# A change to a kernel

A Trainium2 kernel in raw Bass. Each change is traced through the code before it is run; then its result is given, and at the end why.

## The inputs

From the reference program:

~~~python
D_MODEL = 1024
BATCH = 1
SEQ = 2048
DEPTH = 1
DEC_BATCH = 8
DEC_SEQ = 1
PAST_LEN = 2048
PAGE_SIZE = 128
N_HEADS = 8
QK_NOPE = 128
QK_ROPE = 64
V_DIM = 128
Q_RANK = 256
KV_RANK = 128
ATT_WIDTH = N_HEADS * V_DIM
SOFTMAX_SCALE = (QK_NOPE + QK_ROPE) ** -0.5
ROPE_BASE = 10000.0
Q_BLOCK = 128
NEG_INF = -1e30
POOL_WINDOWS = (2, 4, 8, 16)
N_POOL_GROUPS = 4
POOL_GROUP_DIM = 128
POOL_WIDTH = N_POOL_GROUPS * POOL_GROUP_DIM
POOL_HIST = 15
EPS = 1e-6
OFF_KV = Q_RANK
OFF_KR = OFF_KV + KV_RANK
OFF_ZA = OFF_KR + QK_ROPE
OFF_UP = OFF_ZA + ATT_WIDTH
OFF_ZP = OFF_UP + POOL_WIDTH
OFF_GA = OFF_ZP + POOL_WIDTH
OFF_GP = OFF_GA + D_MODEL
IN_COLS = OFF_GP + D_MODEL
SPLIT_POINTS = (OFF_KV, OFF_KR, OFF_ZA, OFF_UP, OFF_ZP, OFF_GA, OFF_GP)
kernel_name = "mla_pool_gated_hybrid_step"
_drawn_inputs = setup_inputs
def setup_inputs(seed: int = 0) -> dict:
    key = jax.random.key(seed)
    ks = jax.random.split(key, 24)
    n_pages = PAST_LEN // PAGE_SIZE
    n_used = DEC_BATCH * n_pages
    n_phys = n_used + n_used // 4
    def nrm(k, shape, scale):
        return jax.random.normal(k, shape, dtype=jnp.float32) * scale
    def gain(k, shape):
        return 1.0 + 0.05 * jax.random.normal(k, shape, dtype=jnp.float32)
    page_table = jax.random.permutation(ks[0], n_phys)[:n_used].reshape(DEC_BATCH, n_pages).astype(jnp.int32)
    return {
        "x_prompt": nrm(ks[1], (BATCH, SEQ, D_MODEL), 1.0),
        "x_sample": nrm(ks[2], (DEC_BATCH, DEC_SEQ, D_MODEL), 1.0),
        "cache_ckv": nrm(ks[3], (DEPTH, n_phys, PAGE_SIZE, KV_RANK), 1.0),
        "cache_krope": nrm(ks[4], (DEPTH, n_phys, PAGE_SIZE, QK_ROPE), 1.0),
        "state_pool": nrm(ks[5], (DEPTH, DEC_BATCH, POOL_HIST, POOL_WIDTH), 1.0),
        "page_table": page_table,
        "g_pre": gain(ks[6], (DEPTH, D_MODEL)),
        "w_in": nrm(ks[7], (DEPTH, D_MODEL, IN_COLS), D_MODEL ** -0.5),
        "g_q": gain(ks[8], (DEPTH, Q_RANK)),
        "w_uq": nrm(ks[9], (DEPTH, Q_RANK, N_HEADS * (QK_NOPE + QK_ROPE)), Q_RANK ** -0.5),
        "g_kv": gain(ks[10], (DEPTH, KV_RANK)),
        "w_uk": nrm(ks[11], (DEPTH, KV_RANK, N_HEADS, QK_NOPE), KV_RANK ** -0.5),
        "w_uv": nrm(ks[12], (DEPTH, KV_RANK, N_HEADS, V_DIM), KV_RANK ** -0.5),
        "w_o_att": nrm(ks[13], (DEPTH, ATT_WIDTH, D_MODEL), ATT_WIDTH ** -0.5),
        "w_pool": nrm(ks[14], (DEPTH, N_POOL_GROUPS, POOL_GROUP_DIM, POOL_GROUP_DIM), POOL_GROUP_DIM ** -0.5),
        "pool_scale": gain(ks[15], (DEPTH, POOL_WIDTH)),
        "w_o_pool": nrm(ks[16], (DEPTH, POOL_WIDTH, D_MODEL), POOL_WIDTH ** -0.5),
        "w_out": nrm(ks[17], (DEPTH, D_MODEL, D_MODEL), D_MODEL ** -0.5),
        "g_final": gain(ks[18], (D_MODEL,)),
    }
def setup_inputs(seed=0):
    import zlib
    import numpy as np
    out = dict(_drawn_inputs(seed))
    spreads = {}
    factors = {'cache_ckv': 5.279, 'cache_krope': 8.0, 'g_q': 8.0, 'pool_scale': 4.223}
    for name, (base, spread) in spreads.items():
        noise = np.random.default_rng([zlib.crc32(name.encode()), seed]).standard_normal(out[name].shape)
        drawn = base * np.exp(spread * noise) if base else spread * noise
        out[name] = __import__('jax').numpy.asarray(drawn.astype(out[name].dtype))
    for name, factor in factors.items():
        out[name] = (out[name] * factor).astype(out[name].dtype)
    return out
~~~

## The kernel

This version passes the check below. Parts that the changes do not touch are left out, as marked.

~~~python
from contextlib import ExitStack
import numpy as np
import concourse.bass as bass
from concourse import mybir
f32 = mybir.dt.float32
f32r = mybir.dt.float32r
i32 = mybir.dt.int32
ALU = mybir.AluOpType
ACT = mybir.ActivationFunctionType
AX = mybir.AxisListType
P = 128
D = 1024
KD = D // P
SEQ = 2048
NDEC = 8
NH = 8
NOPE = 128
ROPE = 64
R = 128
QR = 256
KQ = QR // P
PAST = 2048
PAGE = 128
NPAGES = PAST // PAGE
# ... lines 25 to 29 left out
SCALE = float((NOPE + ROPE) ** -0.5)
NEG = -1e30
PT = SEQ // P
NT = PT + 1
ROWS = NT * P
LAT = QR + R + ROPE
ABS = NH * R
QROPE = NH * ROPE
# ... lines 38 to 43 stand in the diff
NC = -(-(SEQ + NDEC) // T)
TOK = NC * T
SUB = T // 4
TAIL = 23
LAST = SEQ - (NC - 1) * T
def split(e, low, source, high):
    return e.tensor_tensor(low, source, high.bitcast(f32), ALU.subtract)
# ... lines 51 to 55 left out
    for sem, value in waits:
# ... lines 57 to 64 left out
    for sem, value in counts:
# ... lines 66 to 75 left out
def project(nc, io, keep):
    with ExitStack() as ctx:
        def sb(name, shape, dt=f32):
            return ctx.enter_context(nc.sbuf_tensor("a_" + name, shape, dt))
        def sem(name):
            return ctx.enter_context(nc.semaphore("a_" + name))
# ... lines 82 to 91 left out
        half = sb("half", [P, 2])
# ... lines 93 to 127 left out
        q_ok, qabs_ok, qrot_ok = sem("q_ok"), sem("qabs_ok"), sem("qrot_ok")
# ... lines 129 to 133 left out
        def steps(e, step, columns=lambda: None, prepare=lambda: None):
# ... lines 135 to 146 left out
        def _(sp):
# ... lines 148 to 155 left out
            def step(i, pre, new, mid, old):
                if new:
# ... lines 158 to 160 left out
                    sp.dma_start(io["ht"][:, :, bass.ds(n * P, P)], hf[:, :, :]).then_inc(h_out, 16)
# ... lines 162 to 168 left out
                if new:
                    wait_all(sp, first_in, FIRST,
                             (ckv_ok, n + 1))
                    sp.dma_start(io["ckv"][bass.ds(n * P, P), :], norm[:, C0:K0]).then_inc(ckv_out, 16)
                    wait_all(sp, first_in, FIRST,
                             (kr_ok, n + 1))
                    sp.dma_start(io["krope"][bass.ds(n * P, P), :], norm[:, K0:K0 + ROPE]).then_inc(kr_out, 16)
            steps(sp, step)
            for s in (h_out, q_out, ckv_out, kr_out):
                sp.wait_ge(s, 16 * NT)
            sp.wait_ge(x_in, 16 * NT + 16)
        @block.gpsimd
        def _(pool):
            pool.memset(half[:, :], -0.5).then_inc(half_ok, 1)
            pool.wait_ge(half_ok, 1)
            pool.wait_ge(first_in, FIRST)
            def step(i, pre, new, mid, old):
                if pre:
# ... lines 187 to 189 left out
                    pool.tensor_scalar(x_var, x_ss, 1.0 / D, EPS, ALU.mult, ALU.add).then_inc(var_ok, 1)
                    wait(pool, var_ok, i + 1)
                    pool.tensor_tensor(x_rinv, x_var, half[:, 0:1], ALU.pow).then_inc(x_rinv_ok, 1)
                if new:
# ... lines 194 to 199 left out
                    pool.tensor_scalar(l_var[:, 1:2], l_ss[:, 1:2], 1.0 / R, EPS, ALU.mult, ALU.add).then_inc(lvar_ok, 1)
                    wait(pool, lvar_ok, n + 1)
                    pool.tensor_tensor(l_rinv, l_var, half[:, :], ALU.pow).then_inc(rinv_ok, 1)
# ... lines 203 to 206 left out
                    pool.tensor_tensor(ksin[:, :], lat[:, K0:K0 + ROPE], tile_sin, ALU.mult).then_inc(ksq_ok, 1)
# ... lines 208 to 211 left out
                    pool.tensor_tensor(norm[:, K0 + H2:K0 + ROPE], kcos[:, H2:ROPE], ksin[:, 0:H2],
                                       ALU.add).then_inc(kro_ok, 1)
                    wait_all(pool, const_in, CONSTS,
                             (kro_ok, n + 1))
                    pool.tensor_copy(norm[:, K0 + ROPE:K0 + 2 * ROPE], norm[:, K0:K0 + ROPE]).then_inc(kr_ok, 1)
            steps(pool, step)
        @block.scalar
        def _(act):
# ... lines 220 to 223 left out
            def columns():
                act.wait_ge(wlat_in, 16)
                for half in range(2):
                    act.activation(wlat[:, 0, 4 * half:4 * half + 4, :], wlat_f[:, 4 * half:4 * half + 4, :],
                                   ACT.Copy).then_inc(wq_hi, 1)
            def step(i, pre, new, mid, old):
                if pre:
# ... lines 231 to 236 left out
                    act.dma_start(x[:, bass.ds((i + 1) % 2, 1), :], io["x"][bass.ds(following * P, P), :]).then_inc(x_in, 16)
                if mid:
                    m = i - 2
                    wait(act, nt_ok, m + 1)
                    act.activation(qt[:, 0, :, :], ps_norm[:, 0:QR], ACT.Copy).then_inc(nt_hi, 1)
                    act.activation(kt[:, bass.ds(m, 1), 0:2, :].rearrange("p a b t -> p (a b t)"),
                                   ps_norm[:, QR:512], ACT.Copy).then_inc(nt_hi, 1)
                if old:
                    o = i - 3
                    wait(act, q_out, 16 * o)
                    for a in range(2):
                        wait(act, qt_ok, 3 * o + 1 + a)
                        act.activation(qout[:, 4 * a:4 * a + 4, :], ps_q[a][:, :], ACT.Copy).then_inc(qout_a, 1)
                if new:
# ... lines 251 to 254 left out
                    act.activation(lat[:, :], ps_lat[:, 0:LAT], ACT.Copy).then_inc(lat_sb, 1)
# ... lines 256 to 258 left out
                if pre:
                    wait(act, h_out, 16 * i)
                    wait(act, ht_ok, i)
                    for a in range(2):
                        wait(act, xt_ok, 2 * i + 1 + a)
                        act.activation(hf[:, 4 * a:4 * a + 4, :], ps_x[a][:, :], ACT.Copy).then_inc(hf_ok, 1)
# ... lines 265 to 275 left out
        def _(dve):
            def columns():
                for half in range(2):
                    dve.wait_ge(wq_hi, half + 1)
                    at = slice(4 * half, 4 * half + 4)
# ... lines 281 to 287 left out
            def prepare():
# ... lines 289 to 297 left out
                split(dve, wq[:, 1, :, :], wq_f[:, :, :], wq[:, 0, :, :]).then_inc(weights_ok, 1)
            def step(i, pre, new, mid, old):
                if mid:
# ... lines 301 to 304 left out
                    split(dve, kt[:, bass.ds(m, 1), 2:4, :].rearrange("p a b t -> p (a b t)"), ps_norm[:, QR:512],
                          kt[:, bass.ds(m, 1), 0:2, :].rearrange("p a b t -> p (a b t)")).then_inc(nt_lo, 1)
                if pre:
                    wait(dve, x_rinv_ok, i + 1)
                    wait(dve, xt_ok, 2 * i)
                    dve.scalar_tensor_tensor(out=h[:, :], in0=x[:, bass.ds(i % 2, 1), :].rearrange("p a d -> p (a d)"),
                                             scalar=x_rinv, in1=gpre[:, :], op0=ALU.mult, op1=ALU.mult).then_inc(h_ok, 1)
# ... lines 312 to 316 left out
                if pre:
# ... lines 318 to 321 left out
                    split(dve, ht[:, 1, :, :], hf[:, :, :], ht[:, 0, :, :]).then_inc(ht_ok, 1)
                if new:
# ... lines 324 to 327 left out
                    dve.scalar_tensor_tensor(out=norm[:, C0:K0], in0=lat[:, C0:K0], scalar=l_rinv[:, 1:2],
                                             in1=gkv[:, :], op0=ALU.mult, op1=ALU.mult).then_inc(ckv_ok, 1)
# ... lines 330 to 335 left out
                if mid:
                    tile_cos = cos[:, bass.ds(m, 1), :].to_broadcast([P, NH, ROPE])
                    tile_sin = sin[:, bass.ds(m, 1), :].to_broadcast([P, NH, ROPE])
                    wait(dve, q_ok, 3 * m + 3)
# ... lines 340 to 342 left out
                    dve.tensor_tensor(qsin[:, :, :], q_rope, tile_sin, ALU.mult).then_inc(qcos_ok, 1)
                    wait(dve, qcos_ok, m + 1)
                    dve.tensor_tensor(qrot[:, :, 0:H2], qcos[:, :, 0:H2], qsin[:, :, H2:ROPE], ALU.subtract)
                    dve.tensor_tensor(qrot[:, :, H2:ROPE], qcos[:, :, H2:ROPE], qsin[:, :, 0:H2], ALU.add).then_inc(qrot_ok, 1)
            steps(dve, step, columns, prepare)
        @block.tensor
        def _(pe):
# ... lines 350 to 359 left out
            def step(i, pre, new, mid, old):
# ... lines 361 to 398 left out
                if mid:
# ... lines 400 to 402 left out
                    for group, columns in ((0, QROPE), (1, QROPE + 512), (2, 0)):
# ... lines 404 to 407 left out
                        three_products(pe, ps_q[group][:, :], lambda a, k: qt[:, a, k, :],
                                       lambda b, k: wq[:, b, k, columns:columns + 512], KQ).then_inc(q_ok, 1)
            steps(pe, step, prepare=prepare)
def attend_orders():
    units = PT * NGRP
# ... lines 413 to 439 left out
    def needs(step):
# ... lines 441 to 475 left out
        if kind == "H":
            out = [("T", u, *at)]
# ... lines 478 to 480 left out
        return [("H", u, *at)]
    done, orders = {}, {e: [] for e in queues}
    now = {e: 0.0 for e in queues}
    while any(q for e in queues for q in queues[e]):
        engine = min((e for e in queues if any(queues[e])), key=lambda e: now[e])
        ready, later = None, []
        for queue in queues[engine]:
            if queue:
# ... lines 489 to 491 left out
                at = max(times, default=-1.0) + 0.1
                if at <= now[engine]:
                    ready = queue
                    break
                later.append(at)
        if ready is None:
            others = [now[e] for e in queues if e != engine and any(queues[e])]
            now[engine] = min(later + [max(now[engine], min(others, default=0.0)) + 0.05])
            continue
        step = ready.pop(0)
        now[engine] += takes(step)
# ... lines 503 to 509 stand in the diff
        def sem(name):
            return ctx.enter_context(nc.semaphore("b_" + name))
        ident, kt, kv, mask = keep["ident"], keep["kt"], keep["kv"], keep["mask"]
        ps = [ctx.enter_context(nc.psum_tensor(f"b_ps{n}", [P, 512], f32)) for n in range(8)]
# ... lines 514 to 523 left out
        both = sb("both", [P, 2 * HG])
        inverse = sb("inverse", [P, 2 * HG])
        q_in = [sem("q_in0"), sem("q_in1")]
        q_hi, q_half, q_ok = sem("q_hi"), sem("q_half"), sem("q_ok")
        s_ok, s_sb, bias_ok, exp_ok, inv_ok, p_ok = (
            sem("s_ok"), sem("s_sb"), sem("bias_ok"), sem("exp_ok"), sem("inv_ok"), sem("p_ok"))
# ... lines 530 to 535 stand in the diff
        for kind in "STVEP":
            for n, step in enumerate(x for order in orders.values() for x in order if x[0] == kind):
                number[step] = n
        parts = lambda u: -(-(u // NGRP + 1) // PART)
        tiles = lambda u: u // NGRP + 1
# ... lines 541 to 543 left out
        block = ctx.enter_context(nc.Block())
        @block.sync
        def _(sp):
            def load_q(u):
                i, g = u // NGRP, u % NGRP
                if u >= 2:
                    sp.wait_ge(q_hi, 2 * (u - 1))
                    sp.wait_ge(q_ok, u - 1)
                at = 2 * HG
                sp.dma_start(qf[u % 2][:, 0, :, :], io["q"][i, :, HG * g:HG * g + HG, :]).then_inc(q_in[u % 2], 16)
                for half in range(2):
                    pairs = io["q"][i, ROPE * half:ROPE * half + ROPE, at + 2 * g:at + 2 * g + 2, :]
                    for copy in range(2):
                        sp.dma_start(qf[u % 2][ROPE * copy:ROPE * copy + ROPE, 1, half:HG:2, :],
                                     pairs).then_inc(q_in[u % 2], 16)
# ... lines 559 to 564 stand in the diff
                sp.wait_ge(o_out[n], 16 * units // 2)
        @block.gpsimd
        def _(pool):
            for u in range(units):
                pool.wait_ge(q_in[u % 2], 80 * (u // 2 + 1))
                pool.wait_ge(q_hi, 2 * (u + 1))
                if u >= 1:
                    pool.wait_ge(q_ok, u)
                split(pool, qs[u % 2][:, 1, :, :], qf[u % 2][:, 0, :, :], qs[u % 2][:, 0, :, :]).then_inc(q_half, 1)
# ... lines 574 to 579 stand in the diff
                kind, u = step[:2]
                if kind == "Q":
                    act.wait_ge(q_in[u % 2], 80 * (u // 2 + 1))
                    if u >= 2:
                        act.wait_ge(s_ok, number["S", u - 2, HG - 1, chunks(u - 2) - 1] + 1)
# ... lines 585 to 590 stand in the diff
                    act.wait_ge(bias_ok, HG * u + h + 1)
                    act.activation(sp_[row][:, keys], sp_[row][:, keys], ACT.Exp, bias=bias[:, row:row + 1],
                                   scale=SCALE, accum_out=total[:, row, part:part + 1]).then_inc(exp_ok, 1)
                elif kind == "H":
                    n = number["T", u, step[2]]
# ... lines 596 to 598 left out
                    act.activation(pt[n % NPT][:, 0, :], ps_t[n % NTB][:, :], ACT.Copy).then_inc(pt_hi, 1)
                elif kind == "O":
                    i, g = u // NGRP, u % NGRP
                    act.wait_ge(v_ok, last_product(u))
                    if u >= 2:
                        act.wait_ge(o_out[u % 2], 16 * (u // 2))
                    act.activation(ol[u % 2][:, :], ps_o[u % 2][:, :], ACT.Copy).then_inc(ol_ok, 1)
                    act.wait_ge(ol_ok, u + 1)
                    act.dma_start(io["olat"][:, HG * g:HG * g + HG, i * P:i * P + P],
# ... lines 608 to 613 stand in the diff
                if kind == "C":
                    _, _, h, c = step
                    row = (u % 2) * HG + h
                    n = number["S", u, h, c]
                    keys = min(4, tiles(u) - 4 * c) * P
                    dve.wait_ge(s_ok, n + 1)
                    if u >= 2 and c == 0:
                        dve.wait_ge(t_ok, last_turn(u - 2))
                        dve.wait_ge(exp_ok, number["E", u - 2, h, parts(u - 2) - 1] + 1)
                    out, inp = sp_[row][:, 512 * c:512 * c + keys], ps_s[n % NS][:, 0:keys]
                    if c == chunks(u) - 1:
                        dve.tensor_tensor_reduce(out=out, in0=inp, in1=mask[:, 512 - keys:512], scale=1.0,
                                                 scalar=3 * NEG, op0=ALU.add, op1=ALU.max,
                                                 accum_out=top[:, row, c:c + 1]).then_inc(s_sb, 1)
                    else:
                        dve.tensor_scalar(out, inp, 1.0, None, ALU.mult, ALU.max,
                                          accum_out=top[:, row, c:c + 1]).then_inc(s_sb, 1)
                elif kind == "B":
# ... lines 632 to 634 left out
                    dve.tensor_scalar(low[:, row, 0:chunks(u)], top[:, row, 0:chunks(u)], -SCALE, None, ALU.mult,
                                      ALU.min, accum_out=bias[:, row:row + 1]).then_inc(bias_ok, 1)
                elif kind == "I":
                    h = step[2]
                    row = (u % 2) * HG + h
                    dve.wait_ge(exp_ok, number["E", u, h, parts(u) - 1] + 1)
                    whole = total[:, row, 0:1]
                    if parts(u) == 2:
                        whole = both[:, row:row + 1]
                        dve.tensor_tensor(whole, total[:, row, 0:1], total[:, row, 1:2], ALU.add).then_inc(sum_ok, 1)
# ... lines 645 to 650 stand in the diff
                    dve.wait_ge(inv_ok, HG * u + h + 1)
                    dve.tensor_scalar(sp_[row][:, keys], sp_[row][:, keys], inverse[:, row:row + 1], None,
                                      ALU.mult).then_inc(p_ok, 1)
                elif kind == "L":
                    n = number["T", u, step[2]]
                    dve.wait_ge(pt_hi, n + 1)
                    split(dve, pt[n % NPT][:, 1, :], ps_t[n % NTB][:, :], pt[n % NPT][:, 0, :]).then_inc(pt_ok, 1)
        @block.tensor
        def _(pe):
            for step in orders["PE"]:
                u = step[1]
                if step[0] == "S":
# ... lines 663 to 665 left out
                    if h == 0 and c == 0:
                        pe.wait_ge(q_ok, u + 1)
# ... lines 668 to 685 left out
                elif step[0] == "V":
                    j, n = step[2], number[step]
                    pe.wait_ge(pt_ok, n + 1)
                    if j == 0 and u >= 2:
                        pe.wait_ge(ol_ok, u - 1)
                    for k, (a, b) in enumerate(((0, 0), (0, 1), (1, 0))):
# ... lines 692 to 698 stand in the diff
        def sem(name):
            return ctx.enter_context(nc.semaphore("c_" + name))
# ... lines 701 to 722 stand in the diff
        sc = sb("sc", [SH, PAST + NDEC])
        pt = sb("pt", [P, RUN, SH])
        ptn = sb("ptn", [NDEC, SH])
        o = sb("o", [NH, NDEC, R])
        top = sb("top", [SH, 5])
        low = sb("low", [SH, 5])
# ... lines 729 to 738 stand in the diff
        o_sb, o_turned = sem("o_sb"), sem("o_turned")
        pt_turned, pt_ok, o_ok, olat_ok, olat_out = (
            sem("pt_turned"), sem("pt_ok"), sem("o_ok"), sem("olat_ok"), sem("olat_out"))
# ... lines 742 to 756 stand in the diff
            sp.dma_start(io["olat"][:, :, SEQ:TOK], olat[:, :, :]).then_inc(olat_out, 16)
# ... lines 758 to 775 stand in the diff
                    act.wait_ge(s_ok, n - 1)
                act.activation(ckeys[n % 2][:, 0, :, :], ps_c[n % 2][:, :], ACT.Copy).then_inc(keys_hi, 1)
                act.activation(rkeys[n % 2][:, 0, :, :], ps_r[n % 2][:, 0:2 * P], ACT.Copy).then_inc(keys_hi, 1)
            act.wait_ge(bias_ok, 1)
            act.activation(sc[:, :], sc[:, :], ACT.Exp, bias=bias, scale=SCALE, accum_out=total).then_inc(exp_ok, 1)
            act.wait_ge(pt_turned, 1)
            act.activation(pt[:, 0:RUN // 2, :], bank[0][:, :], ACT.Copy).then_inc(pt_ok, 1)
            act.wait_ge(pt_turned, 3)
            act.activation(ptn[:, :], ps_new[0:NDEC, 0:SH], ACT.Copy).then_inc(pt_ok, 1)
            for n in range(2):
                act.wait_ge(o_ok, n + 1)
                act.activation(o[:, 4 * n:4 * n + 4, :], ps_s[n][0:NH, :], ACT.Copy).then_inc(o_sb, 1)
            act.wait_ge(o_turned, 1)
            act.activation(olat[:, :, 0:NDEC].rearrange("p h s -> p s h"),
# ... lines 790 to 812 stand in the diff
                dve.wait_ge(keys_hi, 2 * n + 2)
                split(dve, rkeys[n % 2][:, 1, :, :], ps_r[n % 2][:, 0:2 * P], rkeys[n % 2][:, 0, :, :]).then_inc(keys_ok, 1)
            dve.wait_ge(new_in, 32)
            dve.wait_ge(new_ok, 1)
            dve.tensor_tensor_reduce(out=sc[:, PAST:PAST + NDEC], in0=ps_new[0:SH, 0:NDEC], in1=own[:, :], scale=1.0,
                                     scalar=3 * NEG, op0=ALU.add, op1=ALU.max, accum_out=top[:, 4:5])
            for c in range(4):
                dve.wait_ge(s_ok, STEPS - 3 + c)
                dve.tensor_scalar(sc[:, 512 * c:512 * c + 512], ps_s[c][0:SH, :], 1.0, None, ALU.mult, ALU.max,
                                  accum_out=top[:, c:c + 1]).then_inc(s_sb, 1)
            dve.wait_ge(s_sb, 4)
            dve.tensor_scalar(low[:, :], top[:, :], -SCALE, None, ALU.mult, ALU.min, accum_out=bias).then_inc(bias_ok, 1)
# ... lines 825 to 827 left out
            dve.tensor_scalar(sc[:, :], sc[:, :], inverse, None, ALU.mult).then_inc(p_ok, 1)
            dve.wait_ge(pt_turned, 2)
            dve.tensor_scalar(pt[:, RUN // 2:RUN, :], bank[1][:, :], 1.0, None, ALU.mult).then_inc(pt_ok, 1)
        @block.tensor
        def _(pe):
            def scores(n):
                s, c = n // 4, n % 4
                at = slice(s * SH, s * SH + SH)
                pe.wait_ge(keys_ok, n + 1)
                for k, (a, b) in enumerate(PARTS):
                    pe.matmul(ps_s[c][0:SH, :], qp[:, a, 0, at], ckeys[n % 2][:, b, :, :],
                              start=s == 0 and k == 0, stop=False)
                for half in range(2):
                    for k, (a, b) in enumerate(PARTS):
                        mm = pe.matmul(ps_s[c][0:SH, :].rearrange("q (t a k) -> q t a k", t=2, a=2)[:, :, half, :],
# ... lines 843 to 845 left out
            for n in range(STEPS):
                s, c = n // 4, n % 4
                if c == 0:
                    pe.wait_ge(cache_in[s], 32)
# ... lines 850 to 853 left out
                for j in range(2):
                    at = 4 * c + 2 * j
# ... lines 856 to 858 left out
                if n == 1:
                    pe.wait_ge(q_ok, 2)
# ... lines 861 to 871 left out
            for part_ in range(2):
                for j in range(RUN // 2):
                    at = (part_ * RUN // 2 + j) * P
                    mm = pe.transpose(bank[part_][:, j * SH:j * SH + SH], sc[:, at:at + P], ident[0:SH, 0:SH])
                mm.then_inc(pt_turned, 1)
            pe.transpose(ps_new[0:NDEC, 0:SH], sc[:, PAST:PAST + NDEC], ident[0:SH, 0:SH]).then_inc(pt_turned, 1)
            pe.wait_ge(pt_ok, 3)
            pe.wait_ge(new_in, 32)
            for s in range(NDEC):
                at = slice(s * NH, s * NH + NH)
# ... lines 882 to 912 left out
def merge(nc, io):
    with ExitStack() as ctx:
        def sb(name, shape, dt=f32):
            return ctx.enter_context(nc.sbuf_tensor("d_" + name, shape, dt))
        def sem(name):
            return ctx.enter_context(nc.semaphore("d_" + name))
# ... lines 919 to 952 left out
        half = sb("half", [SUB, 1])
# ... lines 954 to 998 left out
        def _(sp):
# ... lines 1000 to 1005 left out
            def load_latent(c, h):
                sp.dma_start(olf[h % 2][:, :], io["olat"][:, h, bass.ds(c * T, T)]).then_inc(ol_in[h % 2], 16)
# ... lines 1008 to 1158 left out
        def _(pool):
# ... lines 1160 to 1163 left out
            def rms(count, s):
                wait_all(pool, const_in, CONSTS, (ss_ok, count + 1))
                pool.tensor_scalar(fstat[:, s, 1:2], fstat[:, s, 0:1], 1.0 / D, EPS, ALU.mult, ALU.add).then_inc(fvar_ok, 1)
                wait_all(pool, const_in, CONSTS, (fvar_ok, count + 1))
                pool.tensor_tensor(fstat[:, s, 2:3], fstat[:, s, 1:2], half[:, :], ALU.pow).then_inc(rinv_ok, 1)
            with pool.Fori(0, NC) as c:
# ... lines 1170 to 1174 left out
                for g in range(NG):
# ... lines 1176 to 1192 left out
                    pool.tensor_tensor(sums[:, d], t2[:, :], t3[:, :], ALU.add).then_inc(sum_ok, 1)
# ... lines 1194 to 1201 left out
        def _(dve):
            def weights_low(c, k):
                wait_all(dve, const_in, CONSTS, (w_hi, c * NW + k + 1))
                split(dve, wr[k % 2][:, 1, :, :], ws[k % 4][:, :, :], wr[k % 2][:, 0, :, :]).then_inc(w_ok, 1)
# ... lines 1206 to 1209 left out
            for n in range(2):
                dve.wait_ge(h_hi, n + 1)
                split(dve, ht[:, 1, 2 * n:2 * n + 2, :], hf[n][:, :, :], ht[:, 0, 2 * n:2 * n + 2, :]).then_inc(h_ok, 1)
            for n in range(2):
                dve.wait_ge(w_hi, n + 1)
                split(dve, wr[n][:, 1, :, :], ws[n][:, :, :], wr[n][:, 0, :, :]).then_inc(w_ok, 1)
# ... lines 1216 to 1231 left out
            with dve.Fori(0, NC) as c:
                def add_output(n):
                    wait_all(dve, const_in, CONSTS, (xt_ok, c * KD + n + 1), (x_in, c * 16 + 16))
                    dve.tensor_tensor(y[:, :, n * P:n * P + P], y[:, :, n * P:n * P + P],
                                      bank[xt_bank(n)][0:SUB, :].rearrange("p (s d) -> p s d", s=4),
                                      ALU.add).then_inc(y_add, 1)
                for k, (kind, n) in enumerate(ORDER):
# ... lines 1239 to 1244 left out
                    if k in LATENT_SPLIT:
                        h = LATENT_SPLIT.index(k)
                        wait_all(dve, const_in, CONSTS, (ol_hi, c * NH + h + 1))
                        split(dve, ols[h % 2][:, 1, :], olf[h % 2][:, :], ols[h % 2][:, 0, :]).then_inc(ol_ok, 1)
                    if k in POOL_GATE:
# ... lines 1250 to 1252 left out
                        dve.scalar_tensor_tensor(gated_pool[:, :], bank[pm_bank(g)][:, 0:T], pscale[:, g:g + 1],
                                                 zs[:, g, :], ALU.mult, ALU.mult).then_inc(gated_p, 1)
                    if k - 1 in [AT["ZA", h] for h in range(NH)]:
                        h = k - 1 - AT["ZA", 0]
                        wait_all(dve, const_in, CONSTS, (gated_hi, c * NH + h + 1))
                        split(dve, gat[:, 1, h, :], gated[:, :], gat[:, 0, h, :]).then_inc(gated_lo, 1)
                    if kind in ("ZP", "ZA"):
                        z = n if kind == "ZP" else NG + n
                        wait_all(dve, const_in, CONSTS, (sig_ok, c * (NG + NH) + z + 1))
                        dve.tensor_tensor(zs[:, zslot(kind, n), :], product, sig[:, :], ALU.mult).then_inc(silu_ok, 1)
                    if kind == "ZA":
                        wait_all(dve, const_in, CONSTS, (silu_ok, c * (NG + NH) + z + 1),
                                 *([(gated_lo, c * NH + n)] if n else []))
                        dve.tensor_tensor(gated[:, :], bank[o_bank(n)][:, 0:T], zs[:, zslot(kind, n), :],
                                          ALU.mult).then_inc(gated_ok, 1)
                    if kind == "OA":
                        wait_all(dve, const_in, CONSTS, (sa_ok, c * KD + n + 1))
                        dve.tensor_tensor(ya[n % 2][:, :], product, sig[:, :], ALU.mult).then_inc(ya_ok, 1)
                    if kind == "OP":
                        wait_all(dve, const_in, CONSTS, (sp_ok, c * KD + n + 2))
                        for a in range(2):
                            dve.tensor_tensor(gate_p[a][:, :], bank[6 + a][:, 0:T], gate_p[a][:, :],
                                              ALU.mult).then_inc(yp_ok, 1)
                        for a in range(2):
                            wait_all(dve, const_in, CONSTS, (yp_ok, c * KD + n + a + 1), (ya_ok, c * KD + n + a + 1))
                            dve.tensor_tensor(ya[a][:, :], ya[a][:, :], gate_p[a][:, :], ALU.add).then_inc(m_ok, 1)
                        for a in range(2):
                            wait_all(dve, const_in, CONSTS, (m_hi, c * KD + n + a + 1), (m_ok, c * KD + n + a + 1))
                            split(dve, mrg[:, 1, n + a, :], ya[a][:, :], mrg[:, 0, n + a, :]).then_inc(m_lo, 1)
# ... lines 1282 to 1290 left out
                    if k in POOLED_SPLIT:
                        g = POOLED_SPLIT.index(k)
                        wait_all(dve, const_in, CONSTS, (pl_hi, c * NG + g + 1))
                        split(dve, pool2[:, 1, :], pooled[:, :], pool2[:, 0, :]).then_inc(pl_ok, 1)
                    if k in POOL_GATE_SPLIT:
                        g = POOL_GATE_SPLIT.index(k)
                        wait_all(dve, const_in, CONSTS, (gp_hi, c * NG + g + 1))
                        split(dve, gpl[:, 1, g, :], gated_pool[:, :], gpl[:, 0, g, :]).then_inc(gp_lo, 1)
# ... lines 1299 to 1301 left out
                    if k in FINAL:
                        s = FINAL.index(k)
                        wait_all(dve, const_in, CONSTS, (rinv_ok, c * 4 + s + 1))
                        dve.scalar_tensor_tensor(y[:, s, :], y[:, s, :], fstat[:, s, 2:3], gfin[:, :], ALU.mult,
                                                 ALU.mult).then_inc(y_ok, 1)
                add_output(KD - 2)
                add_output(KD - 1)
            for s in range(4):
                dve.wait_ge(rinv_ok, NC * 4 + s + 1)
                dve.scalar_tensor_tensor(y[:, s, :], y[:, s, :], fstat[:, s, 2:3], gfin[:, :], ALU.mult,
                                         ALU.mult).then_inc(y_ok, 1)
        @block.tensor
        def _(pe):
# ... lines 1315 to 1322 left out
            with pe.Fori(0, NC) as c:
                for k, (kind, n) in enumerate(ORDER):
# ... lines 1325 to 1350 left out
                    else:
                        moving = {"OA": gat, "WO": mrg}.get(kind, ht)
                        done = 0
                        if kind == "WO" and n == 0:
                            done = KD - 2
                            three_products(pe, bank[out_bank(kind, n)][:, 0:T], lambda part, j: w[:, part, j, :],
                                           lambda part, j: moving[:, part, j, :], done, last=False)
                            pe.wait_ge(m_lo, c * KD + KD)
                        mm = three_products(pe, bank[out_bank(kind, n)][:, 0:T],
                                            lambda part, j: w[:, part, done + j, :],
                                            lambda part, j: moving[:, part, done + j, :], KD - done, first=done == 0)
# ... lines 1362 to 1370 left out
def finish(outs):
    y = outs["y"][T:]
    tail = outs["u_tail"].transpose(2, 1, 0).reshape(TAIL, NG * P)
    state = np.concatenate([outs["hist_out"], tail[HIST:, None, :]], axis=1)
# ... lines 1375 to 1377 left out
def build(nc, io):
    with ExitStack() as ctx:
        def sb(name, shape, dt=f32):
            return ctx.enter_context(nc.sbuf_tensor(name, shape, dt))
        keep = {
            "ident": sb("ident", [P, P]),
            "mask": sb("mask", [P, 512]),
            "kt": sb("kt", [P, NT, 4, P], f32r),
# ... lines 1386 to 1393 stand in the diff
          "pages", "page_part", "own", "cache_ckv", "cache_krope")
OUTPUTS = {"ckv": (ROWS, R), "krope": (ROWS, ROPE), "y": ((NC + 1) * T, D), "u_tail": (P, NG, TAIL),
           "hist_out": (NDEC, HIST - 1, NG * P)}
SCRATCH = {"olat": (P, NH, TOK), "ht": (P, KD, ROWS), "q": (NT, P, NH + NH // 2, P)}
def laid_out(x_prompt, x_sample, cache_ckv, cache_krope, state_pool, page_table, g_pre, w_in, g_q, w_uq,
             g_kv, w_uk, w_uv, w_o_att, w_pool, pool_scale, w_o_pool, w_out, g_final):
    c = np.ascontiguousarray
    w_in, w_uq, w_uk, w_uv = w_in[0], w_uq[0].reshape(QR, NH, NOPE + ROPE), w_uk[0], w_uv[0]
# ... lines 1402 to 1404 left out
    inv = (10000.0 ** (-np.arange(ROPE // 2) / (ROPE // 2))).astype(np.float32)
    pos = np.minimum(np.arange(ROWS), PAST).astype(np.float32)
    angle = np.tile(pos[:, None] * inv[None, :], (1, 2))
    by_tile = lambda a: c(a.reshape(NT, P, ROPE).transpose(1, 0, 2))
    mask = np.zeros((P, 512), np.float32)
    mask[:, 384:][np.arange(P)[None, :] > np.arange(P)[:, None]] = NEG
    rows = lambda a, k: c(a.reshape(k, P, -1).transpose(1, 0, 2))
# ... lines 1412 to 1418 left out
    for k, (kind, n) in enumerate(ORDER):
        if kind == "OP":
            for a in range(2):
                w[k, :, NG * a:NG * a + NG] = rows(w_o_pool[0][:, (n + a) * P:(n + a + 1) * P], NG)
# ... lines 1423 to 1460 left out
    io = {name: nc.dram_tensor("in_" + name, arrays[name].shape, mybir.dt.from_np(arrays[name].dtype),
                               kind="ExternalInput").ap() for name in INPUTS}
    for shapes, kind in ((OUTPUTS, "ExternalOutput"), (SCRATCH, "Internal")):
        for name, shape in shapes.items():
# ... lines 1465 to 1470 left out
~~~

## The check

Each version is built for the chip and then run in the instruction-level simulator with its race detector on. The run must end, and the outputs must be finite and agree with the reference within bounds. A version can fail by a data race, a semaphore race, a deadlock, NaN or inf, wrong values, a read of memory that it has not written, or a refusal by the build. The simulator fills memory that was never written with NaN and refuses most reads of bytes that still belong to an earlier tile. The race detector takes semaphore waits and drains, with what follows from them, as order. Queue order serves between TensorE's matmuls and transposes, except in the row-tile case below; on another engine it does not order a compute instruction's write after an earlier compute instruction's read, whatever the distance. It also counts as data races, when nothing orders them, two engines on one PSUM bank and 32-partition quadrant, reads included; two matmuls from different row tiles of one tiling mode into one bank and quadrant; and two Pool instructions in which different Q7 cores both read or both write the same 16 partitions, the cores being counted from each operand's start partition. A wait on an engine's compute instruction covers its earlier compute instructions. Most reads of SBUF or PSUM bytes last written under another tensor's name are refused, padding included.

## Change 1, to the kernel above

~~~diff
--- before.py
+++ after.py
@@ -38,6 +38,10 @@
 QCOLS = QROPE + ABS
 NS, NTB, NPT = 4, 2, 3
 PART = 8
+SH = NDEC * NH
+SROW = SH + NH
+RUN = PAST // P
+EARLY = 2
 HG = 4
 NGRP = NH // HG
 T = 412
@@ -503,7 +507,7 @@
         done[step] = now[engine]
         orders[engine].append(step)
     return orders
-def attend(nc, io, keep):
+def attend(nc, io, keep, early):
     with ExitStack() as ctx:
         def sb(name, shape, dt=f32):
             return ctx.enter_context(nc.sbuf_tensor("b_" + name, shape, dt))
@@ -530,6 +534,10 @@
         sum_ok, mask_in = sem("sum_ok"), sem("mask_in")
         t_ok, pt_hi, pt_ok, v_ok, ol_ok = sem("t_ok"), sem("pt_hi"), sem("pt_ok"), sem("v_ok"), sem("ol_ok")
         o_out = [sem("o_out0"), sem("o_out1")]
+        pages, run, rows, q, qc_f, qp_f, qc, qp = (
+            early[name] for name in ("pages", "run", "rows", "q", "qc_f", "qp_f", "qc", "qp"))
+        pages_in, rows_ok, dq_in, q_zero, qc_f_ok, qp_f_ok, dq_hi, dq_ok = (
+            early[name] for name in ("pages_in", "rows_ok", "q_in", "q_zero", "qc_f_ok", "qp_f_ok", "q_hi", "q_ok"))
         orders = attend_orders()
         units = PT * NGRP
         number = {}
@@ -559,6 +567,15 @@
             load_q(0)
             sp.dma_start(mask[:, :], io["mask"]).then_inc(mask_in, 16)
             load_q(1)
+            sp.dma_start(pages[:, :], io["pages"]).then_inc(pages_in, 16)
+            sp.dma_start(run[:, :], io["page_part"]).then_inc(pages_in, 16)
+            sp.wait_ge(q_zero, 1)
+            sp.dma_start(q[:, 0, :, :], io["q"][NT - 1, :, 0:NH, 0:NDEC]).then_inc(dq_in, 16)
+            for half in range(2):
+                for copy in range(2):
+                    sp.dma_start(q[ROPE * copy:ROPE * copy + ROPE, 1 + copy, half:NH:2, :],
+                                 io["q"][NT - 1, ROPE * half:ROPE * half + ROPE, NH:NH + NH // 2, 0:NDEC]
+                                 ).then_inc(dq_in, 16)
             for u in range(2, units):
                 load_q(u)
             for n in range(2):
@@ -574,6 +591,11 @@
                 pool.wait_ge(q_half, u + 1)
                 split(pool, qs[u % 2][ROPE:P, 2, :, :], qf[u % 2][ROPE:P, 1, :, :],
                       qs[u % 2][ROPE:P, 2, :, :]).then_inc(q_ok, 1)
+                if u == 0:
+                    pool.wait_ge(rows_ok, 1)
+                    for sequence in range(EARLY):
+                        fetch_cache(pool, io, rows, sequence, early["cn"][sequence], early["rn"][sequence],
+                                    early["cache_in"][sequence])
         @block.scalar
         def _(act):
             for step in orders["ACT"]:
@@ -585,6 +607,10 @@
                     act.activation(qs[u % 2][:, 0, :, :], qf[u % 2][:, 0, :, :], ACT.Copy).then_inc(q_hi, 1)
                     act.activation(qs[u % 2][:, 2, :, :], qf[u % 2][:, 1, :, :], ACT.Copy).then_inc(q_hi, 1)
                 elif kind == "E":
+                    if step == ("E", 0, 0, 0):
+                        act.wait_ge(qp_f_ok, 1)
+                        act.activation(qp[:, 0, :, :], qp_f[:, :, :], ACT.Copy).then_inc(dq_hi, 1)
+                        act.activation(qc[:, 0, :, :], qc_f[:, :, :], ACT.Copy).then_inc(dq_hi, 1)
                     _, _, h, part = step
                     row = (u % 2) * HG + h
                     keys = slice(part * PART * P, min(tiles(u), (part + 1) * PART) * P)
@@ -608,6 +634,18 @@
                                   ol[u % 2][:, :].rearrange("p (h t) -> p h t", h=HG)).then_inc(o_out[u % 2], 16)
         @block.vector
         def _(dve):
+            dve.wait_ge(pages_in, 32)
+            dve.scalar_tensor_tensor(rows[:, :], pages[:, :], PAGE // RUN, run[:, :], ALU.mult,
+                                     ALU.add).then_inc(rows_ok, 1)
+            dve.memset(q[:, :, :, :], 0.0).then_inc(q_zero, 1)
+            dve.memset(qp_f[:, :, :], 0.0).then_inc(q_zero, 1)
+            dve.wait_ge(dq_in, 80)
+            dve.tensor_copy(qc_f[:, :, :].rearrange("p a (s h) -> p a s h", s=NDEC),
+                            q[:, :, :, :].rearrange("p a h s -> p a s h")).then_inc(qc_f_ok, 1)
+            dve.wait_ge(qc_f_ok, 1)
+            dve.wait_ge(q_zero, 2)
+            dve.tensor_copy(qp_f[:, :, :].rearrange("p a (s c) -> p a s c", s=NDEC)[:, :, :, 0:NH],
+                            qc_f[:, :, :].rearrange("p a (s h) -> p a s h", s=NDEC)).then_inc(qp_f_ok, 1)
             dve.wait_ge(mask_in, 16)
             for step in orders["DVE"]:
                 kind, u = step[:2]
@@ -645,6 +683,11 @@
                         dve.wait_ge(sum_ok, HG * (u - PART * NGRP) + h + 1)
                     dve.reciprocal(inverse[:, row:row + 1], whole).then_inc(inv_ok, 1)
                 elif kind == "P":
+                    if step == ("P", 0, 0, 0):
+                        dve.wait_ge(qp_f_ok, 1)
+                        dve.wait_ge(dq_hi, 2)
+                        split(dve, qp[:, 1, :, :], qp_f[:, :, :], qp[:, 0, :, :]).then_inc(dq_ok, 1)
+                        split(dve, qc[:, 1, :, :], qc_f[:, :, :], qc[:, 0, :, :]).then_inc(dq_ok, 1)
                     _, _, h, part = step
                     row = (u % 2) * HG + h
                     keys = slice(part * PART * P, min(tiles(u), (part + 1) * PART) * P)
@@ -692,7 +735,28 @@
                         mm = pe.matmul(ps_o[u % 2][:, :], kv[:, j, a, :], pt[n % NPT][:, b, :],
                                        start=j == 0 and k == 0, stop=j == tiles(u) - 1 and k == 2)
                     mm.then_inc(v_ok, 1)
-def decode(nc, io, keep):
+def early_decode(nc, ctx):
+    def sb(name, shape, dt=f32):
+        return ctx.enter_context(nc.sbuf_tensor("e_" + name, shape, dt))
+    early = {name: ctx.enter_context(nc.semaphore("e_" + name))
+             for name in ("pages_in", "rows_ok", "q_in", "q_zero", "qc_f_ok", "qp_f_ok", "q_hi", "q_ok")}
+    early["cache_in"] = [ctx.enter_context(nc.semaphore(f"e_cache_in{s}")) for s in range(NDEC)]
+    for name in ("pages", "run", "rows"):
+        early[name] = sb(name, [P, NDEC], i32)
+    early["cn"] = [sb(f"cn{s}", [P, RUN, R]) for s in range(EARLY)]
+    early["rn"] = [sb(f"rn{s}", [P, RUN, ROPE]) for s in range(EARLY)]
+    early["q"] = sb("q", [P, 3, NH, NDEC])
+    early["qc_f"] = sb("qc_f", [P, 3, SH])
+    early["qp_f"] = sb("qp_f", [P, 3, NDEC * SROW])
+    early["qc"] = sb("qc", [P, 2, 3, SH], f32r)
+    early["qp"] = sb("qp", [P, 2, 3, NDEC * SROW], f32r)
+    return early
+def fetch_cache(pool, io, rows, sequence, cn, rn, cache_in):
+    at = bass.IndirectOffsetOnAxis(ap=rows[:, sequence:sequence + 1], axis=0)
+    pool.indirect_dma_start(cn[:, :, :].rearrange("p t r -> p (t r)"), None, io["cache_ckv"], at).then_inc(cache_in, 16)
+    pool.indirect_dma_start(rn[:, :, :].rearrange("p t r -> p (t r)"), None, io["cache_krope"],
+                            at).then_inc(cache_in, 16)
+def decode(nc, io, keep, early):
     with ExitStack() as ctx:
         def sb(name, shape, dt=f32):
             return ctx.enter_context(nc.sbuf_tensor("c_" + name, shape, dt))
@@ -701,22 +765,12 @@
         ident, kt = keep["ident"], keep["kt"]
         bank = [ctx.enter_context(nc.psum_tensor(f"c_ps{n}", [P, 512], f32)) for n in range(8)]
         ps_c, ps_r, ps_s, ps_new, ps_o = bank[0:2], bank[2:4], bank[4:8], bank[2], bank[3]
-        SH = NDEC * NH
-        ROW = SH + NH
-        RUN = PAST // P
         PARTS = ((0, 0), (0, 1), (1, 0))
         STEPS = NDEC * 4
-        pages = sb("pages", [P, NDEC], i32)
-        part = sb("part", [P, NDEC], i32)
-        rows = sb("rows", [P, NDEC], i32)
-        cn = [sb(f"cn{s}", [P, RUN, R]) for s in range(NDEC)]
-        rn = [sb(f"rn{s}", [P, RUN, ROPE]) for s in range(NDEC)]
+        rows, qc, qp, cache_in, q_ok = (early[name] for name in ("rows", "qc", "qp", "cache_in", "q_ok"))
+        cn = early["cn"] + [sb(f"cn{s}", [P, RUN, R]) for s in range(EARLY, NDEC)]
+        rn = early["rn"] + [sb(f"rn{s}", [P, RUN, ROPE]) for s in range(EARLY, NDEC)]
         cnew = sb("cnew", [NDEC, R])
-        q = sb("q", [P, 3, NH, NDEC])
-        qc_f = sb("qc_f", [P, 3, SH])
-        qp_f = sb("qp_f", [P, 3, NDEC * ROW])
-        qc = sb("qc", [P, 2, 3, SH], f32r)
-        qp = sb("qp", [P, 2, 3, NDEC * ROW], f32r)
         ckeys = [sb(f"ckeys{n}", [P, 2, 4, P], f32r) for n in range(2)]
         rkeys = [sb(f"rkeys{n}", [P, 2, 2, P], f32r) for n in range(2)]
         own = sb("own", [SH, NDEC])
@@ -729,10 +783,7 @@
         stat = sb("stat", [SH, 3])
         bias, total, inverse = stat[:, 0:1], stat[:, 1:2], stat[:, 2:3]
         olat = sb("olat", [P, NH, TOK - SEQ])
-        pages_in, rows_ok, q_in, new_in = sem("pages_in"), sem("rows_ok"), sem("q_in"), sem("new_in")
-        cache_in = [sem(f"cache_in{s}") for s in range(NDEC)]
-        q_zero, qc_f_ok, qp_f_ok, q_hi, q_ok = (
-            sem("q_zero"), sem("qc_f_ok"), sem("qp_f_ok"), sem("q_hi"), sem("q_ok"))
+        new_in = sem("new_in")
         turned, keys_hi, keys_ok, s_ok, new_ok = (
             sem("turned"), sem("keys_hi"), sem("keys_ok"), sem("s_ok"), sem("new_ok"))
         s_sb, bias_ok, exp_ok, inv_ok, p_ok = sem("s_sb"), sem("bias_ok"), sem("exp_ok"), sem("inv_ok"), sem("p_ok")
@@ -742,15 +793,6 @@
         block = ctx.enter_context(nc.Block())
         @block.sync
         def _(sp):
-            sp.dma_start(pages[:, :], io["pages"]).then_inc(pages_in, 16)
-            sp.dma_start(part[:, :], io["page_part"]).then_inc(pages_in, 16)
-            sp.wait_ge(q_zero, 1)
-            sp.dma_start(q[:, 0, :, :], io["q"][NT - 1, :, 0:NH, 0:NDEC]).then_inc(q_in, 16)
-            for half in range(2):
-                for copy in range(2):
-                    sp.dma_start(q[ROPE * copy:ROPE * copy + ROPE, 1 + copy, half:NH:2, :],
-                                 io["q"][NT - 1, ROPE * half:ROPE * half + ROPE, NH:NH + NH // 2, 0:NDEC]
-                                 ).then_inc(q_in, 16)
             sp.dma_start(own[:, :], io["own"]).then_inc(new_in, 16)
             sp.dma_start(cnew[:, :], io["ckv"][SEQ:SEQ + NDEC, :]).then_inc(new_in, 16)
             sp.wait_ge(olat_ok, 2)
@@ -758,18 +800,10 @@
             sp.wait_ge(olat_out, 16)
         @block.gpsimd
         def _(pool):
-            pool.wait_ge(rows_ok, 1)
-            for s in range(NDEC):
-                at = bass.IndirectOffsetOnAxis(ap=rows[:, s:s + 1], axis=0)
-                pool.indirect_dma_start(cn[s][:, :, :].rearrange("p t r -> p (t r)"), None, io["cache_ckv"],
-                                        at).then_inc(cache_in[s], 16)
-                pool.indirect_dma_start(rn[s][:, :, :].rearrange("p t r -> p (t r)"), None, io["cache_krope"],
-                                        at).then_inc(cache_in[s], 16)
+            for sequence in range(EARLY, NDEC):
+                fetch_cache(pool, io, rows, sequence, cn[sequence], rn[sequence], cache_in[sequence])
         @block.scalar
         def _(act):
-            act.wait_ge(qp_f_ok, 1)
-            act.activation(qp[:, 0, :, :], qp_f[:, :, :], ACT.Copy).then_inc(q_hi, 1)
-            act.activation(qc[:, 0, :, :], qc_f[:, :, :], ACT.Copy).then_inc(q_hi, 1)
             for n in range(STEPS):
                 act.wait_ge(turned, n + 1)
                 if n >= 2:
@@ -790,23 +824,7 @@
                            ps_o[:, 0:SH].rearrange("p (s h) -> p s h", s=NDEC), ACT.Copy).then_inc(olat_ok, 1)
         @block.vector
         def _(dve):
-            dve.wait_ge(pages_in, 32)
-            dve.scalar_tensor_tensor(rows[:, :], pages[:, :], PAGE // RUN, part[:, :], ALU.mult,
-                                     ALU.add).then_inc(rows_ok, 1)
-            dve.memset(q[:, :, :, :], 0.0).then_inc(q_zero, 1)
-            dve.memset(qp_f[:, :, :], 0.0).then_inc(q_zero, 1)
             dve.memset(olat[:, :, NDEC:TOK - SEQ], 0.0).then_inc(olat_ok, 1)
-            dve.wait_ge(q_in, 80)
-            dve.tensor_copy(qc_f[:, :, :].rearrange("p a (s h) -> p a s h", s=NDEC),
-                            q[:, :, :, :].rearrange("p a h s -> p a s h")).then_inc(qc_f_ok, 1)
-            dve.wait_ge(qc_f_ok, 1)
-            dve.wait_ge(q_zero, 2)
-            dve.tensor_copy(qp_f[:, :, :].rearrange("p a (s c) -> p a s c", s=NDEC)[:, :, :, 0:NH],
-                            qc_f[:, :, :].rearrange("p a (s h) -> p a s h", s=NDEC)).then_inc(qp_f_ok, 1)
-            dve.wait_ge(qp_f_ok, 1)
-            dve.wait_ge(q_hi, 2)
-            split(dve, qp[:, 1, :, :], qp_f[:, :, :], qp[:, 0, :, :]).then_inc(q_ok, 1)
-            split(dve, qc[:, 1, :, :], qc_f[:, :, :], qc[:, 0, :, :]).then_inc(q_ok, 1)
             for n in range(STEPS):
                 dve.wait_ge(keys_hi, 2 * n + 1)
                 split(dve, ckeys[n % 2][:, 1, :, :], ps_c[n % 2][:, :], ckeys[n % 2][:, 0, :, :])
@@ -1386,8 +1404,9 @@
             "kv": sb("kv", [P, NT, 2, R], f32r),
         }
         project(nc, io, keep)
-        attend(nc, io, keep)
-        decode(nc, io, keep)
+        early = early_decode(nc, ctx)
+        attend(nc, io, keep, early)
+        decode(nc, io, keep, early)
     merge(nc, io)
 INPUTS = ("x", "w_lat", "w_uq_t", "w_uk_t", "w_uq_rope", "g_pre", "g_kv", "g_q", "cos", "sin", "mask", "ident",
           "w", "w_uv", "w_pool", "pool_scale", "head", "hist", "hist_t", "pick", "g_final",
~~~

### Trace

1. Hunks, in the diff's order.
   - Constants: module names `SH`=64, `SROW`=72, `RUN`=16, `EARLY`=2.
   - `attend` takes `early`, and unpacks 8 tensors and 8 semaphores from it.
   - sync in attend: 2 loads (`pages`, `run`), a wait on `q_zero`, then 5 loads into `q`.
   - Pool in attend: after unit 0's split, a wait on `rows_ok` and 4 indirect DMAs into `cn`/`rn` 0 and 1.
   - ACT in attend: two copies before step E(0,0,0). DVE: a prelude, and two splits at P(0,0,0).
   - New `early_decode` and `fetch_cache`.
   - `decode`: tensors and semaphores taken from `early`; the matching DMA, Pool, ACT and DVE blocks removed.
   - `build`: `early` is entered on the build's `ctx`, between project and attend.

2. Names. `early_decode` makes keys pages_in, rows_ok, q_in, q_zero, qc_f_ok, qp_f_ok, q_hi, q_ok, the list cache_in, and pages, run, rows, cn, rn, q, qc_f, qp_f, qc, qp. Every key that `attend` or `decode` asks for is among them. Does `early["q_in"]` overwrite attend's own `q_in`? No: it is bound as `dq_in`, likewise `dq_hi` and `dq_ok`. In decode the local `ROW` becomes `SROW` with the same value, 64+8=72. Decode lines left out might use a removed name; no printed line does, and the printed `for part_ in range(2)` is independent of the removed `part`.

3. Space during attend, where 48 KB is new. Is there room? Bytes per partition:
   - early: 3×32=96; cn 2×8192=16384; rn 2×4096=8192; q 768; qc_f 768; qp_f 3×576×4=6912; qc 1536; qp 13824. Sum 48480.
   - keep: ident 512, mask 2048, kt 17×4×128×4=34816, kv 17408. Sum 54784.
   - attend, inferred from use: qf 2×4096, qs 2×6144, eight `sp_` rows of 2048 fp32 = 65536, pt 3×4096, ol 2×2048. Sum 102400, plus about 420 of statistics.
   
   Total is about 206,080. The Trainium skill's SBUF page gives about 208 KiB usable, so about 6.8 KB remains. The declarations of qf, qs, sp_, pt and ol are left out, so this total is an estimate from the slices. Decode's own total is unchanged: its early tensors only moved.

4. Semaphore counts of the prelude. `pages_in`: two DMAs of 16 meet `dve.wait_ge(pages_in, 32)`. `dq_in`: 1 plus 2×2 DMAs, 5×16=80, meets `dve.wait_ge(dq_in, 80)`. `q_zero`: `sp.wait_ge(q_zero, 1)` is met by the `q` memset, issued before the `qp_f` memset on the same engine. VectorE's queue is strict FIFO by the skill's PSUM page, and both increments are attached to engine instructions, so count 1 stands for the first memset.

5. Prelude data order, DVE. `rows` is written after `pages_in` 32. The `q` memset is followed by DMA writes that wait for it. The `qc_f` copy reads `q` after 80, so all five transfers have landed; full count is what the DMA page asks for. Rows of `q` not loaded are zeros under the name e_q. The `qp_f` copy reads `qc_f` after `qc_f_ok` 1 and overwrites the `qp_f` memset after `q_zero` 2. The two writes and the reads are each covered by a wait.

6. DRAM source `io["q"][NT - 1]`. Was tile 16 written before attend? Near its end, project's sync runs `for s in (h_out, q_out, ckv_out, kr_out): sp.wait_ge(s, 16 * NT)`, which includes `q_out`, and the reader in attend is the same sync engine. Closed.

7. ACT. Is the guard ever true? The E step unpacks as `_, _, h, part = step`, and `number["E", u, h, ...]` has the same four-element form, so ("E",0,0,0) exists: unit 0 has tiles(0)=1, parts(0)=1. ACT waits `qp_f_ok` 1, then reads `qp_f` and `qc_f`. The `qc_f` write is earlier on DVE than the `qp_f_ok` instruction, and a wait on a compute instruction covers earlier compute ones. It writes `qp[:, 0]` and `qc[:, 0]`, each once, both f32r outputs as in the removed code.

8. DVE at P. The step unpacks the same way, so ("P",0,0,0) exists once. The splits wait `dq_hi` 2, both ACT copies, and read `qp_f` and `qp[:,0]`, all starting at partition 0. They write slot 1 only, which nobody touched. `keys` and `row` are assigned after the block, and the split does not use them. `dq_ok` reaches 2.

9. Could these waits close a cycle? sync: `load_q(0)` and `load_q(1)` skip their waits as u<2, then the `q_zero` wait needs only DVE's prelude. DVE's prelude needs only sync DMAs and no ACT, Pool or PE work. ACT's wait at E(0,0,0) needs only the prelude. DVE's wait at P(0,0,0) needs ACT copies issued before E(0,0,0), and that P step already depends on this E through the inverse. Pool's `rows_ok` wait at u=0 needs DVE's second instruction. `load_q(2)` waits `q_hi` 2 and `q_ok` 1, from ACT's Q step for unit 0 and Pool's unit 0, neither needing anything later on sync. Should a Q step for unit 2 stand before E in ACT's order, it waits for S of unit 0 in any case. No cycle appears.

10. Pool's early DMAs. `rows` is read after `rows_ok` 1. The destinations `cn`, `rn` 0 and 1 belong to `early`, outside attend's and decode's stacks, so transfers still in flight at attend's end cannot meet another tensor. In decode, `pe.wait_ge(cache_in[s], 32)` uses the same semaphore object and needs both transfers. Sequences 2 to 7 are fetched by `range(EARLY, NDEC)`, into lists concatenated so that index s agrees. `rows` needs no new wait there, since Pool already waited for it.

11. Decode's Pool now starts DMAs into `cn2` with no wait, where earlier `rows_ok` stood first. Could that write over attend's live `sp_` or `qf`? It starts in a new `nc.Block()`. The removed wait ordered Pool after the DVE instruction that wrote `rows`, and so after DVE's earlier compute. The unchanged `sp.dma_start(own[:, :], ...)` and attend's `load_q(0)` also open their blocks with unguarded writes to reused space, so the design rests on the block boundary joining engines. The printed lines do not state how Block joins, and attend's output DMAs are waited by `sp.wait_ge(o_out[n], 16 * units // 2)`. No fault follows from the printed lines.

12. Remaining decode waits. `pe.wait_ge(q_ok, 2)` at n==1 uses early's `q_ok`, already 2. ACT's loop now opens on `turned`, and DVE's on `keys_hi`; neither used q data itself. `olat_ok` still gets 1 from the memset and 1 from ACT, so sync's wait for 2 stands. The padding of `qp` (columns 8 to 71 of each 72) is zero from the memset, copied and split, so each sequence's 64-column slice at s×64 finds its heads at offset 8s.

13. Lifetime. `early` closes with the build's `ctx`, before `merge(nc, io)`. The semaphore total is 16 early plus roughly 20 in attend. Names carry the e_ prefix; no printed name collides.

14. Weighing. No wait is short of its increments, no read precedes its write, and every moved buffer outlives its users. The riskiest new access is the fetch into `cn`/`rn` that outlives attend; `pe.wait_ge(cache_in[s], 32)` closes it. The residual doubts are the inferred space total and the unguarded Pool DMA at decode's start. The forecast is a pass.

Verdict before the run: it passes the check (chance of passing: 86 in 100).

### Result

The version failed with a data race.

~~~text
RaceCondition: Serialization hazard (Pool instruction with Q7 core 0 reading SBUF partitions 64-79 then Pool instruction with Q7 core 4 reading SBUF partitions 64-79): the earlier instruction is Pool instruction #178 and engine Pool is only synchronized with Pool instructions through #177 when the current instruction issues; two Q7 cores both reading, or both writing, the same 16 SBUF partitions at the same time can corrupt data and hang the Pool engine (seen on trn2 hardware). Make the Pool engine wait for the earlier instruction's completion before it issues the current one.
Earlier instruction:
I-1346 :  PL TensorTensor wait:S[b_q_half]>=1 out=[dt.float32r@b_qs0_set+99328:[[1536, 64], [1, 512]]] in=[dt.float32@b_qf0_set+66048:[[1024, 64], [1, 512]], dt.float32@b_qs0_set+99328:[[1536, 64], [1, 512]]] op=AluOpType.subtract  update:S[b_q_ok]++1
Current instruction:
I-1350 :  PL DMACopy out=[dt.float32@e_cn0_set:[[2048, 128], [1, 2048]]] in=[dt.float32@in_cache_ckv_set:[[2048, 1280], [1, 2048]], dt.int32@e_rows_set:[[8, 128], [1, 1]], R[Pool_last_index_1348]] queue=qPoolDynamic mode=Copy oob_is_err=True cce_op=AluOpType.bypass single_packet=False ant_dge_precooked=False  update:S[e_cache_in0]+=16
~~~

## Trying a fix

The earlier instruction, #178, is unit 0's second Pool split. Its operands are `qs[u % 2][ROPE:P, 2, :, :]` and `qf[u % 2][ROPE:P, 1, :, :]`, which start at partition 64, so Q7 core 0 reads partitions 64-79. The current one is the first indirect DMA of `fetch_cache`; its `rows` operand starts at partition 0, so core 4 reads partitions 64-79. The added `if u == 0` block waits only for `rows_ok`, a VectorE instruction. Pool's last wait on itself, `q_half` at 1, covers #177, the full split, and not #178. The repair has to supply completion of #178 before the fetch: `q_ok` at 1. Decode's `fetch_cache` calls likewise follow the last unit's half split with no printed Pool wait, so Pool should also wait for `q_ok` at `units` before leaving attend.

~~~diff
--- before.py
+++ after.py
@@ -594,7 +594,9 @@
                 if u == 0:
                     pool.wait_ge(rows_ok, 1)
+                    pool.wait_ge(q_ok, 1)
                     for sequence in range(EARLY):
                         fetch_cache(pool, io, rows, sequence, early["cn"][sequence], early["rn"][sequence],
                                     early["cache_in"][sequence])
+            pool.wait_ge(q_ok, units)
         @block.scalar
         def _(act):
~~~

Attend's `q_ok` gets one increment per unit, so 1 is reached by #178 and `units` by the last split; neither wait needs another engine beyond what that split needs, so no cycle arises. The four fetches all read `rows` from partition 0. Unit 1's full split keeps that core mapping, and its `q_half` wait covers the fetches before the next half split. What remains is a hidden fault at decode's opening, or in the inferred space total. Chance of passing: 85 in 100.

The patched version failed with a data race.

~~~text
RaceCondition: Serialization hazard (Pool instruction with Q7 core 4 reading SBUF partitions 64-79 then Pool instruction with Q7 core 0 reading SBUF partitions 64-79): the earlier instruction completes at semaphore $153 >= 32 and engine Pool has only waited for $153 >= 0 when the current instruction issues; two Q7 cores both reading, or both writing, the same 16 SBUF partitions at the same time can corrupt data and hang the Pool engine (seen on trn2 hardware). Make the Pool engine wait for the earlier instruction's completion before it issues the current one.
Earlier instruction:
[cut]
~~~

### A second try, on top of the first

The first pair is gone, and the run shows the reverse one that it hid; the first forecast was wrong that `q_half` covers the fetches. The message is cut before the instructions' text. Core 4 reading partitions 64-79 fits a `fetch_cache` DMA, whose `rows` operand starts at partition 0. Completion at 32 fits the second of a sequence's two DMAs, 16 each on `cache_in`. Core 0 reading 64-79 is a split from `ROPE:P`, so most likely unit 1's. Its wait on `q_half` covers Pool compute, but this DMA completes at its own semaphore, which Pool never waited for: 0 against 32. The added fetch among the splits brought this about. Pool has to wait for 32 on both early `cache_in` semaphores before the next half split; directly after the fetches suffices.

~~~diff
--- before.py
+++ after.py
@@ -598,4 +598,6 @@
                         fetch_cache(pool, io, rows, sequence, early["cn"][sequence], early["rn"][sequence],
                                     early["cache_in"][sequence])
+                    for sequence in range(EARLY):
+                        pool.wait_ge(early["cache_in"][sequence], 32)
             pool.wait_ge(q_ok, units)
         @block.scalar
~~~

Each early `cache_in` gets exactly two increments of 16, so 32 is reached and covers both DMAs; the transfers read inputs and need no other engine, so no deadlock arises. PE's later wait for 32 in decode still holds. The six decode fetches read `rows` from partition 0 and are each awaited by PE before that stage ends, as before the change. The risk left is a further fault at the stage boundary, or the space estimate. Chance of passing: 87 in 100.

The patched version passed the check.

The patched version passed, so no race is left that the check sees; it was not run on a chip. The fault is cured with more order than needed: unit 1's full split also waits for both early sequences' transfers, giving up that overlap, though only its half split needs this. `pool.wait_ge(q_ok, units)` was not tested alone; whether it is needed depends on how one block joins the next, which the printed lines do not state. The second try's choice of unit 1's split was inferred from a cut message.

## Why change 1 failed

The rule that decides the first pair is in the check's statement: two Pool instructions in which different Q7 cores both read the same 16 partitions race, the cores being counted from each operand's start partition. An indirect DMA's index operand counts as such a read.

The second pair adds a rule about completion. A wait on a later Pool compute instruction does not cover a DMA issued from the Pool queue; here the DMA completes at its own semaphore. So the fetch needs a wait on each side when it stands between half splits: one for the split before it, one for its own completion before the split after it.

Before the change all fetches stood in decode, after every split of attend, behind a block boundary and a wait on `rows_ok`. That placement likely protected them, though the printed lines do not state how blocks join.

The chip may be exposed too: the message says that such a pair of reads can corrupt data and hang the Pool engine, as seen on trn2 hardware, and the Trainium skill's GPSIMD page says consecutive Pool instructions are no barrier between cores. No run on a chip is shown here.

The trace in hindsight. Step 10 went wrong. It closed the early DMAs with "`rows` is read after `rows_ok` 1" and looked at destinations and counts, but at neither of the Pool's neighbouring half splits, the one before the fetches and the one after them. It did not count the index operand `rows[:, sequence:sequence + 1]` as a read by the Pool's cores, though it is an SBUF read of 128 partitions. The slice `ROPE:P` starts at 64, and the check names this kind of pairing. The printed loop waits for `q_ok` only at `if u >= 1:` in the next unit, after the fetches, and has no Pool wait on `cache_in` at all.

Step 11 asked only about memory reuse at decode's start and left that to the block boundary. Step 14 named the fetch as the riskiest access but closed it with PE's `cache_in` wait, which orders consumers and not the Pool's cores, so its forecast of a pass was wrong. Step 9's deadlock search holds, and the patched version ran to its end.

To carry over. When an indirect DMA is put on the Pool queue among Pool compute instructions that read some of the index operand's partitions through other Q7 cores, because their operands start at another partition, check two orders. The earlier instruction's completion must be ordered before the DMA, and the DMA's own full count before the next such instruction, for example by a Pool wait or by a chain of waits that ends in one. The index read counts as a Pool read by Q7 cores.
